# A change to a kernel

A Trainium2 kernel in raw Bass. Each change is traced through the code before it is run; then its result is given, and at the end why.

## The inputs

From the reference program:

~~~python
D_MODEL = 1024
BATCH = 1
SEQ = 1024
DEPTH = 1
SSD_EXPAND = 2
SSD_D_INNER = SSD_EXPAND * D_MODEL
SSD_HEAD_DIM = 64
SSD_N_HEADS = SSD_D_INNER // SSD_HEAD_DIM
SSD_N_GROUPS = 4
SSD_HEADS_PER_GROUP = SSD_N_HEADS // SSD_N_GROUPS
SSD_D_STATE = 128
SSD_CONV_WIDTH = 4
SSD_CHUNK = 128
SSD_CONV_DIM = SSD_D_INNER + 2 * SSD_N_GROUPS * SSD_D_STATE
ATTN_HEAD_DIM = 64
ATTN_N_HEADS = D_MODEL // ATTN_HEAD_DIM
ATTN_N_KV_HEADS = 4
ATTN_REP = ATTN_N_HEADS // ATTN_N_KV_HEADS
ATTN_WINDOW = 128
ATTN_WIDTH = ATTN_N_HEADS * ATTN_HEAD_DIM
KV_WIDTH = ATTN_N_KV_HEADS * ATTN_HEAD_DIM
ROPE_THETA = 10000.0
FFN_D_FF = 2816
FFN_CONV_WIDTH = 3
NORM_EPS = 1e-6
IN_SIZES = (SSD_D_INNER, SSD_CONV_DIM, SSD_N_HEADS, ATTN_WIDTH, KV_WIDTH, KV_WIDTH, D_MODEL, D_MODEL)
IN_PROJ_DIM = sum(IN_SIZES)
kernel_name = "hybrid_ssd_swa_sink_gated_convffn"
~~~

The reference program's inputs, by name, type and shape:

~~~text
x: float32 [1, 1024, 1024]
positions: int32 [1, 1024]
norm_mix_pre_w: float32 [1, 1024]
w_in: float32 [1, 1024, 8736]
ssd_conv_w: float32 [1, 4, 3072]
ssd_conv_b: float32 [1, 3072]
ssd_dt_bias: float32 [1, 32]
ssd_a_log: float32 [1, 32]
ssd_d: float32 [1, 32]
ssd_norm_w: float32 [1, 2048]
ssd_w_out: float32 [1, 2048, 1024]
attn_sinks: float32 [1, 16]
attn_w_out: float32 [1, 1024, 1024]
w_mix_out: float32 [1, 1024, 1024]
norm_mix_post_w: float32 [1, 1024]
norm_ffn_pre_w: float32 [1, 1024]
ffn_w_up: float32 [1, 1024, 5632]
ffn_conv_w: float32 [1, 3, 5632]
ffn_conv_b: float32 [1, 5632]
ffn_w_down: float32 [1, 2816, 1024]
norm_ffn_post_w: float32 [1, 1024]
~~~

## The kernel

This version passes the check below. Parts that the changes do not touch are left out, as marked.

~~~python
from contextlib import ExitStack
import concourse.bass as bass
from concourse import mybir
P = 128
SEQ = 1024
D = 1024
KT = D // P
NT = SEQ // P
HALF = 512
INNER = 2048
NH = 32
NG = 4
HPG = NH // NG
HD = 64
GW = HPG * HD
# ... lines 16 to 18 left out
REP = AH // NG
# ... lines 20 to 25 left out
FF = 2816
FT = FF // P
# ... lines 28 to 41 left out
    for _ in range(count):
# ... lines 43 to 47 left out
TURN = turn_parts(9)
def hybrid_block_kernel(nc, A, out):
    def scratch(name, shape):
        return nc.dram_tensor(name, shape, F32, kind="Internal").ap()
# ... lines 52 to 55 left out
    gate_s = scratch("gate_s", (2 * KT, P, SEQ))
    o_s = scratch("o_s", (KT, P, SEQ))
    y_s = scratch("y_s", (2 * KT, P, SEQ))
    x2_s = scratch("x2_s", (NT, P, D))
    with ExitStack() as whole:
        def hold(ctx, name, shape, dt=F32):
            return ctx.enter_context(nc.sbuf_tensor(name, shape, dt))
        ident = hold(whole, "ident", [P, P])
        consts_done = whole.enter_context(nc.semaphore("consts_done"))
        with ExitStack() as early:
# ... lines 66 to 78 left out
            front(nc, A, rows_s, acs_s, feat_s, tok_s, ident, utri, band, ones, consts_done, u_hi, u_lo,
# ... lines 80 to 88 stand in the diff
    def __enter__(self):
        self.ctx.__enter__()
        return self
    def __exit__(self, *a):
        self.ctx.__exit__(*a)
        self.nc.clear_and_free_semaphores(self.used)
        self.nc.all_engine_barrier()
    def sb(self, name, shape, dt=F32):
        return self.ctx.enter_context(self.nc.sbuf_tensor(f"{self.tag}_{name}", shape, dt))
    def ps(self, name, shape):
        return self.ctx.enter_context(self.nc.psum_tensor(f"{self.tag}_{name}", shape, F32))
    def sem(self, name):
        self.used.append(self.nc.alloc_semaphore(name=f"{self.tag}_{name}"))
        return self.used[-1]
    def sems(self, name, n):
        return [self.sem(f"{name}{i}") for i in range(n)]
    def block(self):
        return self.ctx.enter_context(self.nc.Block())
class Chain:
    def __init__(self, eng, sem, base=0):
        self.eng, self.sem, self.n, self.base = eng, sem, 0, base
# ... lines 110 to 115 left out
def matmul3(pe, dst, s_hi, s_lo, m_hi, m_lo, first, last):
    pe.matmul(dst, s_hi, m_hi, start=first, stop=False)
    pe.matmul(dst, s_hi, m_lo, start=False, stop=False)
    return pe.matmul(dst, s_lo, m_hi, start=False, stop=last)
# ... lines 120 to 128 left out
class Carry:
    def __init__(self, nc, ctx):
        def hold(name, shape, dt=F32):
            return ctx.enter_context(nc.sbuf_tensor(name, shape, dt))
# ... lines 133 to 138 left out
        self.ps = ctx.enter_context(nc.psum_tensor("ps_zg", [P, 2, HALF], F32))
        self.used = []
        def sem(name):
            self.used.append(nc.alloc_semaphore(name=f"carry_{name}"))
            return self.used[-1]
# ... lines 144 to 151 left out
def front(nc, A, rows_s, acs_s, feat_s, tok_s, ident, utri, band, ones, consts_done, u_hi, u_lo,
          dt_v, acs, ea, decay, cdecay, cos_t, sin_t, carry):
    TAPS = 4
    XR = 4
    OR = 4
    W = NT * NH
    with Stage(nc, "fr") as s:
# ... lines 159 to 163 left out
        stat = s.sb("stat", [P, NT, 6])
        r_w = s.sb("r_w", [P, 2, KT, RW], F32R)
        o_t = s.sb("o_t", [P, OR, RW])
        w_raw, w_hi, w_lo = carry.g_raw, carry.g_hi, carry.g_lo
        ps_a = s.ps("ps_a", [P, SEQ])
        ps = (ps_a[:], carry.ps[:].rearrange("p a n -> p (a n)"))
# ... lines 170 to 192 left out
        x_in = s.sems("x_in", XR)
        row_in, sq_done, v_ready, r0_ready, xn_ready = (s.sem(n) for n in "row_in sq_done v_ready r0_ready xn_ready".split())
# ... lines 195 to 198 left out
        stored = s.sems("stored", OR)
# ... lines 200 to 204 left out
        w_in, f_stored, t_stored = s.sems("w_in", 2), s.sems("f_stored", 2), s.sems("t_stored", 2)
        hi_done, lo_done, product_done, tap_done, conv_own, conv_done, silu_done, turned, t_out = (
            s.sem(n) for n in "hi_done lo_done product_done tap_done conv_own conv_done silu_done turned t_out".split())
        block = s.block()
# ... lines 209 to 217 left out
            def load_x(t):
                if t >= XR:
                    sp.wait_ge(t_done, t - XR + 1)
                sp.dma_start(x_t[:, t % XR], x_tiles[t]).then_inc(x_in[t % XR], 16)
# ... lines 222 to 333 left out
            def split(i, j):
                f = 2 * i + j
                act.wait_ge(w_in[j], 16 * (i + 1))
                act.activation(w_hi[:, j], w_raw[:, j], ACT.Copy).then_inc(hi_done, 1)
# ... lines 338 to 440 left out
            def split(i, j):
                f = 2 * i + j
                dve.wait_ge(hi_done, f + 1)
                dve.tensor_tensor(w_lo[:, j], w_raw[:, j], w_hi[:, j].bitcast(F32), ALU.subtract).then_inc(lo_done, 1)
# ... lines 445 to 596 left out
            def turn(f, j, first):
                pe.wait_ge(silu_done, f + 1)
                if first:
                    pe.wait_ge(u_lo_done, NT)
                else:
                    pe.wait_ge(t_out, f)
                for t in range(NT):
                    last = pe.transpose(ps_t[:, t], xc[:, j, t * P:(t + 1) * P], ident[:])
                last.then_inc(turned, 1)
# ... lines 606 to 662 left out
def mixers(nc, A, rows_s, acs_s, feat_s, tok_s, gate_s, o_s, y_s, ident, utri, band, u_hi, u_lo,
           dt_v, acs, ea, decay, cdecay, cos_t, sin_t, carry):
    R2 = HD // 2
    with Stage(nc, "mx") as s:
        z_hi, z_lo, g_raw, g_hi, g_lo = carry.z_hi, carry.z_lo, carry.g_raw, carry.g_hi, carry.g_lo
        g_out = s.sb("g_out", [P, 2, HALF])
        x_in = s.sb("x_in", [P, 2, GW])
# ... lines 670 to 684 left out
        y_t = s.sb("y_t", [P, 2, 4, P])
        stat = s.sb("stat", [P, 6])
# ... lines 687 to 702 left out
        p_t = s.sb("p_t", [P, REP, 2, P])
# ... lines 704 to 707 left out
        ps_s = s.ps("ps_s", [P, 2, 2, 2 * P])
# ... lines 709 to 714 left out
        rows_in, norm_in, step_in = s.sem("rows_in"), s.sem("norm_in"), s.sems("step_in", 2)
# ... lines 716 to 721 left out
        gated, sq_done, v_ready, r0_ready, yn_ready, y_turned, y_out = (
            s.sem(n) for n in "gated sq_done v_ready r0_ready yn_ready y_turned y_out".split())
        rotated, qk_turned, q_ready, scored, masked, max_ready, exp_done, sink_done, p_turned, p_ready, pv_done, o_ready, o_turned, o_out = (
            s.sem(n) for n in "rotated qk_turned q_ready scored masked max_ready exp_done sink_done p_turned p_ready pv_done o_ready o_turned o_out".split())
        dve_own, pool_own, act_own = s.sem("dve_own"), s.sem("pool_own"), s.sem("act_own")
        block = s.block()
# ... lines 728 to 839 left out
        def _(act):
# ... lines 841 to 863 left out
            def group(g, first, last):
                for c in range(NT):
                    j, n = c % 2, NT * g + c
                    opening = first and c == 0
# ... lines 868 to 887 left out
                    keys = P if c == 0 else 2 * P
# ... lines 889 to 896 left out
                    act.activation(g_out[:, j], ps_g[:], ACT.Copy).then_inc(gate_out, 1)
                    act.wait_ge(gate_out, n + 1)
                    act.dma_start(gate_s[4 * g + c // 2, :, j * HALF:(j + 1) * HALF], g_out[:, j]).then_inc(g_stored[j], 16)
# ... lines 900 to 917 stand in the diff
                group(g, False, False)
            group(NG - 1, False, True)
            outputs(NG - 1, NT - 1, False)
            for sems in (g_stored, y_stored, o_stored):
# ... lines 922 to 924 left out
        def _(dve):
# ... lines 926 to 939 left out
            def group(g, first, last):
# ... lines 941 to 945 left out
                for c in range(NT):
                    j, n = c % 2, NT * g + c
                    opening = first and c == 0
# ... lines 949 to 965 left out
                    keys, start = (P, 1) if c == 0 else (2 * P, 0 if j else 1)
# ... lines 967 to 1027 left out
        def _(pe):
            def gate(g, c, ks, opening):
                j, w = c % 2, (c // 2) % 2
                if ks[0] == 0:
                    pe.wait_ge(g_lo_done, 4 * g + c // 2 + 1)
                    if not opening:
                        pe.wait_ge(gate_out, NT * g + c)
                for k in ks:
                    last = matmul3(pe, ps_g[:], g_hi[:, w, k], g_lo[:, w, k], u_hi[:, k, j * HALF:(j + 1) * HALF],
                                   u_lo[:, k, j * HALF:(j + 1) * HALF], k == 0, k == KT - 1)
                if ks[-1] == KT - 1:
                    last.then_inc(gate_done, 1)
# ... lines 1040 to 1079 left out
            def group(g, first, last_group):
                for c in range(NT):
                    j, n = c % 2, NT * g + c
                    opening = first and c == 0
# ... lines 1084 to 1103 left out
                    keys = P if c == 0 else 2 * P
                    for r in range(REP):
                        lo = (r % 2) * HD
# ... lines 1107 to 1134 left out
            with pe.Fori(1, NG - 1) as g:
                group(g, False, False)
# ... lines 1137 to 1349 stand in the diff
    PB = 2 * NBK
# ... lines 1351 to 1360 stand in the diff
        w_hi = at("w_hi", 72, [P, 2, KT, P], F32R)
        w_lo = at("w_lo", 80, [P, 2, KT, P], F32R)
# ... lines 1363 to 1371 stand in the diff
        e_hi = at("e_hi", 184, [P, EARLY, HALF], F32R)
        e_lo = at("e_lo", 194, [P, EARLY, HALF], F32R)
        cw = at("cw", 204, [P, FT, 2, TAPS + 1])
        d_f = xc[:, 0].rearrange("p (j n) -> p j n", j=2)
        f_post = xc[:, 1]
        ssq = at("ssq", 204.75, [P, 2, TH, KT])
        v, r0, tmp, r = (at(n, 205 + i / 16, [P, 2, TH]) for i, n in enumerate(("v", "r0", "tmp", "r")))
# ... lines 1379 to 1389 stand in the diff
        product_done, tap_done, tap_own, conv_done, gelu_done, ff_done = (
            s.sem(n) for n in "product_done tap_done tap_own conv_done gelu_done ff_done".split())
        post_in, x2_in, late_in, out_stored, late_stored = (
            s.sem(n) for n in "post_in x2_in late_in out_stored late_stored".split())
        block_used, f_hi_done, f_lo_done, f_out, f_turned, t_out = (
            s.sem(n) for n in "block_used f_hi_done f_lo_done f_out f_turned t_out".split())
        fsq_done, fv_ready, ln_done, fr0_ready, out_ready, down_own = (
            s.sem(n) for n in "fsq_done fv_ready ln_done fr0_ready out_ready down_own".split())
# ... lines 1398 to 1405 stand in the diff
                return early[:, k].rearrange("p (a n) -> p a n", a=2)
            if k < FT - 1:
# ... lines 1408 to 1412 left out
        def crossed(q):
            return q in (0, PAIRS - 1, PAIRS)
        def block_of(q, p):
            return (p // 2, p % 2) if crossed(q) else (p % NBK, p // NBK)
# ... lines 1417 to 1423 stand in the diff
            if h:
                return product(0, t)
            k = 2 * KT + 2 * t if t < 3 else KT
            return ff[:, k:k + 2, 0:HALF].rearrange("p a (b c) -> p a b c", b=4)
        def row_tile(ap):
# ... lines 1429 to 1438 stand in the diff
                    sp.wait_ge(h_ready, t - 1)
                sp.dma_start(x_t[:, t % 2], x_tiles[t]).then_inc(x_in[t % 2], 16)
            def load_down(m):
# ... lines 1442 to 1468 stand in the diff
            sp.wait_ge(ff_done, FT)
            sp.dma_start(f_post, A["ffn_post_row"].partition_broadcast(P)).then_inc(post_in, 16)
            for m in range(8, 2 * PAIRS * PB):
# ... lines 1472 to 1474 left out
                sp.dma_start(row_tile(out_tiles[TH + t]), product(1, t)).then_inc(late_stored, 16)
# ... lines 1476 to 1481 stand in the diff
            for j in range(2):
                pool.wait_ge(stored[j], 16 * NT // 2)
            pool.wait_ge(f_lo_done, FT)
            for t in range(TH):
                pool.dma_start(residual(0, t), row_tile(x2_s[t])).then_inc(x2_in, 16)
            for t in range(TH):
                pool.wait_ge(out_ready, t + 1)
                pool.dma_start(row_tile(out_tiles[t]), product(0, t)).then_inc(out_stored, 16)
            pool.wait_ge(out_stored, 16 * TH)
            for t in range(TH):
                pool.dma_start(residual(1, t), row_tile(x2_s[TH + t])).then_inc(late_in, 16)
        @block.scalar
        def _(act):
            def rstd(t, n, src_ap, junk_ap):
                act.activation(junk_ap, src_ap, ACT.Square, accum_out=stat[:, n, t, 0:1]).then_inc(sq_done, 1)
                act.wait_ge(v_ready, 2 * t + n + 1)
                act.activation(stat[:, n, t, 2:3], stat[:, n, t, 1:2], ACT.Ln).then_inc(act_own, 1)
                act.wait_ge(act_own, 2 * t + n + 1)
                act.activation(stat[:, n, t, 3:4], stat[:, n, t, 2:3], ACT.Exp, scale=-0.5).then_inc(r0_ready, 1)
            def split_h(t):
# ... lines 1502 to 1514 stand in the diff
                    act.wait_ge(ff_done, k + 1)
                act.activation(down_part(True, k), ff_of(h, k), ACT.Copy).then_inc(f_hi_done, 1)
# ... lines 1517 to 1519 left out
            def pair(i, first):
# ... lines 1521 to 1536 left out
            def copy_out(q, j):
# ... lines 1538 to 1543 left out
                act.activation(d_f[:, j], ps_d(q, j), ACT.Copy).then_inc(f_out, 1)
            def root(h):
                act.wait_ge(fv_ready, h + 1)
# ... lines 1547 to 1570 stand in the diff
            pair(0, True)
            with act.Fori(1, FT - 1) as i:
                pair(i, False)
# ... lines 1574 to 1623 left out
        def _(dve):
# ... lines 1625 to 1628 left out
            def rstd(t, n):
                dve.wait_ge(sq_done, 2 * t + n + 1)
                dve.tensor_scalar(stat[:, n, t, 1:2], stat[:, n, t, 0:1], 1.0 / D, EPS, ALU.mult, ALU.add).then_inc(v_ready, 1)
                dve.wait_ge(r0_ready, 2 * t + n + 1)
                newton(dve, own, stat[:, n, t, 3:4], stat[:, n, t, 1:2], stat[:, n, t, 4:5], stat[:, n, t, 5:6])
            def split_h(t):
                dve.wait_ge(h_hi_done, t + 1)
# ... lines 1636 to 1646 stand in the diff
                dve.wait_ge(f_hi_done, h * FT + k + 1)
                dve.tensor_tensor(down_part(False, k), ff_of(h, k), down_part(True, k).bitcast(F32),
                                  ALU.subtract).then_inc(f_lo_done, 1)
# ... lines 1650 to 1662 left out
            def pair(i):
# ... lines 1664 to 1667 left out
            def to_tokens(f):
# ... lines 1669 to 1672 left out
                place = ff[:, h * KT + f % KT, 0:HALF].rearrange("p (t c) -> p t c", c=P)
                dve.tensor_tensor(place, ps_f[:, j], f_post[:, (f % KT) * P:(f % KT + 1) * P].unsqueeze(1).to_broadcast([P, TH, P]),
                                  ALU.mult).then_inc(t_out, 1)
            def down_rstd(h):
# ... lines 1677 to 1682 left out
                do(dve.tensor_scalar(tmp[:, h], tmp[:, h], -0.5, 1.5, ALU.mult, ALU.add))
                do(dve.tensor_tensor(r[:, h], r0[:, h], tmp[:, h], ALU.mult))
# ... lines 1685 to 1711 stand in the diff
            i = FT - 1
# ... lines 1713 to 1760 left out
        def _(pe):
            def turn(t):
                pe.wait_ge(h_ready, t + 1)
                if t:
                    pe.wait_ge(h_lo_done, t)
                for k in range(KT):
                    last = pe.transpose(ps_t[:, k], y_t[:, t % 3, k * P:(k + 1) * P], ident[:])
# ... lines 1768 to 1774 stand in the diff
                    last.then_inc(mix_done, 1)
            def up(j, h, ks=range(KT)):
                for k in ks:
                    last = matmul3(pe, ps[:, SLOT[j], h * HALF:(h + 1) * HALF], w_hi[:, j, k], w_lo[:, j, k],
                                   h_hi[:, k, h * HALF:(h + 1) * HALF], h_lo[:, k, h * HALF:(h + 1) * HALF],
                                   k == 0, k == KT - 1)
                return last
            def turn_down(f):
# ... lines 1783 to 1785 left out
                    pe.wait_ge(fsq_done, f - 1)
# ... lines 1787 to 1811 stand in the diff
            pe.wait_ge(h_lo_done, NT)
            for j in range(2):
                up(j, 1).then_inc(product_done, 1)
# ... lines 1815 to 1821 stand in the diff
            for q in range(2 * PAIRS):
                if q == 1:
                    pe.wait_ge(conv_done, 2 * FT)
                if q >= 2:
                    pe.wait_ge(f_out, 2 * q - 2)
# ... lines 1827 to 1833 stand in the diff
                        n = k - BLK[b][0]
                        last = matmul3(pe, ps_d(q, j).rearrange("p (a n) -> p a n", a=2), w_hi[:, m % 2, n], w_lo[:, m % 2, n],
                                       down_part(True, k), down_part(False, k), k == 0, k == FT - 1)
# ... lines 1837 to 1844 left out
def lay_out(x, positions, norm_mix_pre_w, w_in, ssd_conv_w, ssd_conv_b, ssd_dt_bias, ssd_a_log, ssd_d,
# ... lines 1846 to 1856 left out
    w_up = ffn_w_up[0].reshape(D, 2, FT, P).transpose(0, 2, 1, 3).reshape(D, 2 * FF)
# ... lines 1858 to 1876 left out
        "w_attn_out": tiles(attn_w_out[0], P),
# ... lines 1878 to 1880 left out
        "w_up": tiles(w_up, P),
# ... lines 1882 to 1898 left out
~~~

## The check

Each version is built for the chip and then run in the instruction-level simulator with its race detector on. The run must end, and the outputs must be finite and agree with the reference within bounds. A version can fail by a data race, a semaphore race, a deadlock, NaN or inf, wrong values, a read of memory that it has not written, or a refusal by the build. The simulator fills memory that was never written with NaN and refuses most reads of bytes that still belong to an earlier tile.

## Change 1, to the kernel above

~~~diff
--- before.py
+++ after.py
@@ -80,9 +80,7 @@
                   dt_v, acs, ea, decay, cdecay, cos_t, sin_t, carry)
             mixers(nc, A, rows_s, acs_s, feat_s, tok_s, gate_s, o_s, y_s, ident, utri, band, u_hi, u_lo,
                    dt_v, acs, ea, decay, cdecay, cos_t, sin_t, carry)
-        with nc.sbuf_tensor("merged", [P, KT, SEQ], F32, side="right") as merged:
-            merge(nc, A, gate_s, o_s, y_s, merged)
-            back(nc, A, merged, x2_s, out, ident)
+        late(nc, A, gate_s, o_s, y_s, x2_s, out, ident)
 class Stage:
     def __init__(self, nc, tag):
         self.nc, self.tag, self.ctx, self.used = nc, tag, ExitStack(), []
@@ -900,18 +898,18 @@
                     if c == NT - 1 and not last:
                         for k in range(4, KT):
                             split_z(g + 1, k)
+                    act.wait_ge(p_turned, n + 1)
+                    if not opening:
+                        act.wait_ge(pv_done, n)
+                    b = keys // P
+                    act.activation(p_t[:, :, 0:b], ps_s[:].rearrange("p a b (k n) -> p (a b) k n", n=P)[:, :, 0:b],
+                                   ACT.Copy).then_inc(p_ready, 1)
                     act.wait_ge(gated, n + 1)
                     act.activation(silu[:], y1[:], ACT.Square, accum_out=stat[:, 0:1]).then_inc(sq_done, 1)
                     act.wait_ge(v_ready, n + 1)
                     act.activation(stat[:, 2:3], stat[:, 1:2], ACT.Ln).then_inc(act_own, 1)
                     act.wait_ge(act_own, n + 1)
                     act.activation(stat[:, 3:4], stat[:, 2:3], ACT.Exp, scale=-0.5).then_inc(r0_ready, 1)
-                    act.wait_ge(p_turned, n + 1)
-                    if not opening:
-                        act.wait_ge(pv_done, n)
-                    b = keys // P
-                    act.activation(p_t[:, :, 0:b], ps_s[:].rearrange("p a b (k n) -> p (a b) k n", n=P)[:, :, 0:b],
-                                   ACT.Copy).then_inc(p_ready, 1)
             act.preload_act_table_set("natural_log_exp_and_others")
             group(0, True, False)
             with act.Fori(1, NG - 1) as g:
@@ -1137,213 +1135,7 @@
             group(NG - 1, False, True)
             values(NG - 1, NT - 1)
             turn_outputs(NG - 1, NT - 1, False)
-def merge(nc, A, gate_s, o_s, y_s, merged):
-    RING = 3
-    with Stage(nc, "mg") as s:
-        w_raw = s.sb("w_raw", [P, 2, KT, P])
-        w_hi = s.sb("w_hi", [P, 2, KT, P], F32R)
-        w_lo = s.sb("w_lo", [P, 2, KT, P], F32R)
-        src = s.sb("src", [P, RING, SEQ])
-        o_hi = s.sb("o_hi", [P, KT, SEQ], F32R)
-        o_lo = s.sb("o_lo", [P, KT, SEQ], F32R)
-        y_hi = s.sb("y_hi", [P, KT, SEQ], F32R)
-        y_lo = s.sb("y_lo", [P, KT, SEQ], F32R)
-        sig = s.sb("sig", [P, 2, SEQ])
-        ps = s.ps("ps", [P, 2, SEQ])
-        w_in, s_in, sig_in = s.sems("w_in", 2), s.sems("s_in", RING), s.sems("sig_in", 2)
-        w_hi_done, w_lo_done, s_hi_done, s_lo_done, sig_done, scaled, out_done, block_used = (
-            s.sem(n) for n in "w_hi_done w_lo_done s_hi_done s_lo_done sig_done scaled out_done block_used".split())
-        block = s.block()
-        PAIRS = KT // 2
-        EARLY_USES = [len(range(a, KT, RING)) for a in range(RING)]
-        LATE_USES = [EARLY_USES[a] + (PAIRS if a < 2 else 0) for a in range(RING)]
-        def ssd_blocks(i):
-            return ((0, 0), (1, 0), (0, 1), (1, 1)) if i is START else ((0, 0), (0, 1), (1, 0), (1, 1))
-        START = "first pair"
-        def number(i):
-            return 0 if i is START else i
-        @block.sync
-        def _(sp):
-            def load_sig(T_next, place, gate_tile):
-                sp.wait_ge(out_done, T_next - 1)
-                sp.dma_start(sig[:, place], gate_s[gate_tile]).then_inc(sig_in[place], 16)
-            def load_ssd(i, q, p):
-                j, b = ssd_blocks(i)[p]
-                sp.wait_ge(w_lo_done, q - 1)
-                sp.dma_start(w_raw[:, p % 2], A["w_ssd_out"][4 * number(i) + (2 * j + b)]).then_inc(w_in[p % 2], 16)
-            def attn_pair(i):
-                for j in range(2):
-                    f = 2 * i + j
-                    sp.wait_ge(w_lo_done, f + 1)
-                    sp.dma_start(w_raw[:, j], A["w_attn_out"][f + 2]).then_inc(w_in[j], 16)
-                    load_sig(f + 2, j, f + (2 + KT))
-            for j in range(2):
-                sp.dma_start(w_raw[:, j], A["w_attn_out"][j]).then_inc(w_in[j], 16)
-            for j in range(2):
-                sp.dma_start(sig[:, j], gate_s[KT + j]).then_inc(sig_in[j], 16)
-            with sp.Fori(0, PAIRS - 1) as i:
-                attn_pair(i)
-            for j in range(2):
-                load_ssd(START, KT + j, j)
-                load_sig(KT + j, j, j)
-            for i in (START,):
-                for p in range(2, 4):
-                    load_ssd(i, KT + p, p)
-                for p in range(2):
-                    load_ssd(1, KT + 4 + p, p)
-                    load_sig(KT + 2 + p, p, 2 + p)
-            def ssd_pair(i):
-                for p in range(4):
-                    nxt = (i, p + 2) if p < 2 else (i + 1, p - 2)
-                    load_ssd(nxt[0], KT + 4 * i + p + 2, nxt[1])
-                    if p % 2:
-                        j = p // 2
-                        load_sig(KT + 2 * i + j + 2, j, 2 * i + j + 2)
-            with sp.Fori(1, PAIRS - 1) as i:
-                ssd_pair(i)
-            for p in range(2, 4):
-                load_ssd(PAIRS - 1, KT + 4 * (PAIRS - 1) + p, p)
-        @block.gpsimd
-        def _(pool):
-            for n in range(KT):
-                if n >= RING:
-                    pool.wait_ge(s_lo_done, n - RING + 1)
-                pool.dma_start(src[:, n % RING], o_s[n]).then_inc(s_in[n % RING], 16)
-            with pool.Fori(0, PAIRS) as i:
-                for a in range(2):
-                    pool.wait_ge(s_lo_done, 2 * i + (KT + a - 1))
-                    pool.dma_start(src[:, a], y_s[2 * i + a]).then_inc(s_in[a], 16)
-            for m in range(KT):
-                n = 2 * KT + m
-                pool.wait_ge(s_lo_done, n - 1 if m < RING else n - RING + 1)
-                pool.dma_start(src[:, m % RING], y_s[KT + m]).then_inc(s_in[m % RING], 16)
-        @block.scalar
-        def _(act):
-            def split_w(use, slot):
-                act.wait_ge(w_in[slot], 16 * (use + 1))
-                act.activation(w_hi[:, slot], w_raw[:, slot], ACT.Copy).then_inc(w_hi_done, 1)
-            def split_s(dst, k, slot, use):
-                act.wait_ge(s_in[slot], 16 * (use + 1))
-                act.activation(dst[:, bass.ds(k, 1)].rearrange("p a n -> p (a n)"), src[:, slot], ACT.Copy).then_inc(s_hi_done, 1)
-            def sigmoid(pair_no, j):
-                act.wait_ge(sig_in[j], 16 * (pair_no + 1))
-                act.activation(sig[:, j], sig[:, j], ACT.Sigmoid).then_inc(sig_done, 1)
-            def attn_pair(i):
-                for j in range(2):
-                    sigmoid(i, j)
-                    split_s(y_hi, 2 * i + j, j, EARLY_USES[j] + i)
-                    act.wait_ge(block_used, 2 * i + j + 1)
-                    split_w(i + 1, j)
-            def ssd_pair(i, last):
-                for p in range(4):
-                    if p in (0, 2):
-                        sigmoid(PAIRS + number(i), p // 2)
-                    if i is START and p < 2:
-                        for m in range(4 * p, 4 * p + 4):
-                            split_s(o_hi, m, m % RING, LATE_USES[m % RING] + m // RING)
-                    if not (last and p >= 2):
-                        act.wait_ge(block_used, KT + 4 * number(i) + p + 1)
-                        split_w(PAIRS + 2 * number(i) + (p + 2) // 2, p % 2)
-            split_w(0, 0)
-            for n in range(KT):
-                split_s(o_hi, n, n % RING, n // RING)
-                if n == 0:
-                    split_w(0, 1)
-            with act.Fori(0, PAIRS) as i:
-                attn_pair(i)
-            ssd_pair(START, False)
-            with act.Fori(1, PAIRS - 1) as i:
-                ssd_pair(i, False)
-            ssd_pair(PAIRS - 1, True)
-        @block.vector
-        def _(dve):
-            def split_w(q, slot):
-                dve.wait_ge(w_hi_done, q + 1)
-                dve.tensor_tensor(w_lo[:, slot], w_raw[:, slot], w_hi[:, slot].bitcast(F32), ALU.subtract).then_inc(w_lo_done, 1)
-            def split_s(n, hi, lo, k, slot):
-                at = lambda t: t[:, bass.ds(k, 1)].rearrange("p a n -> p (a n)")
-                dve.wait_ge(s_hi_done, n + 1)
-                dve.tensor_tensor(at(lo), src[:, slot], at(hi).bitcast(F32), ALU.subtract).then_inc(s_lo_done, 1)
-            def tile_of(f):
-                return merged[:, bass.ds(f, 1)].rearrange("p a n -> p (a n)")
-            def attn_pair(i):
-                for j in range(2):
-                    f = 2 * i + j
-                    split_s(KT + f, y_hi, y_lo, f, j)
-                    dve.wait_ge(sig_done, f + 1)
-                    dve.wait_ge(block_used, f + 1)
-                    dve.tensor_tensor(tile_of(f), sig[:, j], ps[:, j], ALU.mult).then_inc(out_done, 1)
-                    split_w(f + 2, j)
-            def ssd_pair(i, last):
-                for p in range(4):
-                    q = KT + 4 * number(i) + p
-                    if i is START and p < 2:
-                        for m in range(4 * p, 4 * p + 4):
-                            split_s(2 * KT + m, o_hi, o_lo, m, m % RING)
-                    j, b = ssd_blocks(i)[p]
-                    if b:
-                        f = 2 * number(i) + j
-                        dve.wait_ge(sig_done, KT + f + 1)
-                        dve.wait_ge(block_used, q + 1)
-                        dve.tensor_tensor(sig[:, j], sig[:, j], ps[:, j], ALU.mult).then_inc(scaled, 1)
-                        dve.wait_ge(scaled, f + 1)
-                        dve.tensor_tensor(tile_of(f), tile_of(f), sig[:, j], ALU.add).then_inc(out_done, 1)
-                    if not (last and p >= 2):
-                        split_w(q + 2, p % 2)
-            split_w(0, 0)
-            for n in range(KT):
-                split_s(n, o_hi, o_lo, n, n % RING)
-                if n == 0:
-                    split_w(1, 1)
-            with dve.Fori(0, PAIRS) as i:
-                attn_pair(i)
-            ssd_pair(START, False)
-            with dve.Fori(1, PAIRS - 1) as i:
-                ssd_pair(i, False)
-            ssd_pair(PAIRS - 1, True)
-        @block.tensor
-        def _(pe):
-            def part(j, slot, k, hi, lo, h, first, last):
-                return matmul3(pe, ps[:, j, h * HALF:(h + 1) * HALF], w_hi[:, slot, k], w_lo[:, slot, k],
-                               hi[:, k, h * HALF:(h + 1) * HALF], lo[:, k, h * HALF:(h + 1) * HALF], first, last)
-            for k in range(KT):
-                for j in range(2):
-                    if k == 0:
-                        pe.wait_ge(w_lo_done, j + 1)
-                    if j == 0:
-                        pe.wait_ge(s_lo_done, k + 1)
-                    for h in range(2):
-                        last = part(j, j, k, o_hi, o_lo, h, k == 0, k == KT - 1)
-                    if k == KT - 1:
-                        last.then_inc(block_used, 1)
-            with pe.Fori(1, PAIRS) as i:
-                for j in range(2):
-                    f = 2 * i + j
-                    pe.wait_ge(w_lo_done, f + 1)
-                    pe.wait_ge(out_done, f - 1)
-                    for h in range(2):
-                        for k in range(KT):
-                            last = part(j, j, k, o_hi, o_lo, h, k == 0, k == KT - 1)
-                    last.then_inc(block_used, 1)
-            def ssd_pair(i):
-                for p, (j, b) in enumerate(ssd_blocks(i)):
-                    q = KT + 4 * number(i) + p
-                    hi, lo = (o_hi, o_lo) if b else (y_hi, y_lo)
-                    if not b:
-                        pe.wait_ge(out_done, KT + 2 * number(i) + j - 1)
-                    pe.wait_ge(w_lo_done, q + 1)
-                    if i is START and p == 0:
-                        pe.wait_ge(s_lo_done, 2 * KT)
-                    for k in range(KT):
-                        if i is START and p == 2:
-                            pe.wait_ge(s_lo_done, 2 * KT + k + 1)
-                        for h in range(2):
-                            last = part(j, p % 2, k, hi, lo, h, b == 0 and k == 0, b == 1 and k == KT - 1)
-                    last.then_inc(block_used, 1)
-            ssd_pair(START)
-            with pe.Fori(1, PAIRS) as i:
-                ssd_pair(i)
-def back(nc, A, merged, x2_s, out, ident):
+def late(nc, A, gate_s, o_s, y_s, x2_s, out, ident):
     TAPS = 3
     BLK = ((0, 5), (5, 6), (11, 6), (17, 5))
     NBK = len(BLK)
@@ -1351,10 +1143,11 @@
     PAIRS = KT // 2
     TH = NT // 2
     EARLY = BLK[0][1]
+    MERGE = 3 * KT
     LATE = 17408
-    with Stage(nc, "bk") as s:
+    with Stage(nc, "lt") as s:
         def at(name, kb, shape, dt=F32):
-            return nc.alloc_sbuf_tensor_at(f"bk_{name}", shape, dt, offset=LATE + int(kb * 1024))
+            return nc.alloc_sbuf_tensor_at(f"lt_{name}", shape, dt, offset=LATE + int(kb * 1024))
         h_hi = at("h_hi", 0, [P, KT, SEQ], F32R)
         h_lo = at("h_lo", 32, [P, KT, SEQ], F32R)
         w_raw = at("w_raw", 64, [P, 2, KT, P])
@@ -1363,9 +1156,11 @@
         m_hi = at("m_hi", 88, [P, KT, D], F32R)
         m_lo = at("m_lo", 120, [P, KT, D], F32R)
         y_t = at("y_t", 152, [P, 3, D])
+        sig = at("sig", 164, [P, 2, SEQ])
         post = at("post", 164, [P, D])
         pre = at("pre", 168, [P, D])
         stat = at("stat", 172, [P, 2, NT, 6])
+        merged = at("merged", 174.75, [P, KT, SEQ])
         x_t = merged[:, 0:2]
         ff = at("ff", 88, [P, FT, SEQ])
         xc = at("xc", 176, [P, 2, SEQ])
@@ -1379,11 +1174,14 @@
         ps = s.ps("ps", [P, 3, D])
         ps_t = s.ps("ps_t", [P, KT, P])
         ps_f = ps_t[:].rearrange("p (j t) n -> p j t n", j=2)
-        junk = ps[:, 2, 0:HALF]
-        SLOT = (2, 0)
-        rows_in, m_in, x_in, stored = s.sem("rows_in"), s.sems("m_in", 5), s.sems("x_in", 2), s.sems("stored", 2)
-        s_hi_done, s_lo_done, m_hi_done, m_lo_done, mix_done, sq_done, v_ready, r0_ready = (
-            s.sem(n) for n in "s_hi_done s_lo_done m_hi_done m_lo_done mix_done sq_done v_ready r0_ready".split())
+        junk = ps[:, 1, 0:HALF]
+        SLOT = (1, 2)
+        s_in, sig_in = s.sems("s_in", 3), s.sems("sig_in", 2)
+        s_hi_done, s_lo_done, sig_done, merge_done, scaled, out_done, o_free = (
+            s.sem(n) for n in "s_hi_done s_lo_done sig_done merge_done scaled out_done o_free".split())
+        rows_in, m_in, x_in, stored = s.sem("rows_in"), s.sems("m_in", 3), s.sems("x_in", 2), s.sems("stored", 2)
+        c_hi_done, c_lo_done, m_hi_done, m_lo_done, mix_done, sq_done, v_ready, r0_ready = (
+            s.sem(n) for n in "c_hi_done c_lo_done m_hi_done m_lo_done mix_done sq_done v_ready r0_ready".split())
         y_ready, x2_ready, h_ready, turned, h_hi_done, h_lo_done, act_own, dve_own = (
             s.sem(n) for n in "y_ready x2_ready h_ready turned h_hi_done h_lo_done act_own dve_own".split())
         cw_in, w_in, w_hi_done, w_lo_done = s.sem("cw_in"), s.sems("w_in", 2), s.sem("w_hi_done"), s.sem("w_lo_done")
@@ -1398,8 +1196,13 @@
         block = s.block()
         x_tiles = A["x"].rearrange("(t p) d -> t p d", p=P)
         out_tiles = out.rearrange("(t p) d -> t p d", p=P)
-        def m_raw(k):
-            return w_raw[:, k % 5].rearrange("p k n -> p (k n)") if k % 5 < 2 else y_t[:, k % 5 - 2]
+        def merge_w(n):
+            return A["w_attn_out"][n] if n < KT else A["w_ssd_out"][2 * (n % KT) + n // KT - 1]
+        def operand(n):
+            hi, lo = (m_hi, m_lo) if n // KT == 1 else (h_hi, h_lo)
+            return hi[:, n % KT], lo[:, n % KT]
+        def mix_slot(t):
+            return (t + 2) % 3
         def down_part(hi, k):
             early, whole, ring = (e_hi, h_hi, w_hi) if hi else (e_lo, h_lo, w_lo)
             if k < EARLY:
@@ -1417,7 +1220,7 @@
         def ends(q, j):
             return PB if j else (PB - 1 if crossed(q) else NBK)
         def ps_d(q, j):
-            return ps[:, 0 if q % 2 else 1, j * HALF:(j + 1) * HALF]
+            return ps[:, 2 if q % 2 else 0, j * HALF:(j + 1) * HALF]
         def product(h, t):
             return ff[:, h * KT:(h + 1) * KT, t * P:(t + 1) * P].rearrange("p (a b) c -> p a b c", a=2)
         def residual(h, t):
@@ -1429,10 +1232,20 @@
             return ap.rearrange("p (a b c) -> p a b c", a=2, b=4)
         @block.sync
         def _(sp):
+            def load_merge(n):
+                if n >= 2:
+                    sp.wait_ge(w_lo_done, n - 1)
+                sp.dma_start(w_raw[:, n % 2], merge_w(n)).then_inc(w_in[n % 2], 16)
+            def load_sig(n):
+                if n >= 2:
+                    sp.wait_ge(out_done, n - 1)
+                sp.dma_start(sig[:, n % 2], gate_s[KT + n if n < KT else n % KT]).then_inc(sig_in[n % 2], 16)
             def load_mix(k):
-                if k >= 5:
-                    sp.wait_ge(m_lo_done, k - 4)
-                sp.dma_start(m_raw(k), A["w_mix"][:, k]).then_inc(m_in[k % 5], 16)
+                if k < 3:
+                    sp.wait_ge(s_lo_done, MERGE - 2 + k)
+                else:
+                    sp.wait_ge(m_lo_done, k - 2)
+                sp.dma_start(y_t[:, k % 3], A["w_mix"][:, k]).then_inc(m_in[k % 3], 16)
             def load_x(t):
                 if t >= 2:
                     sp.wait_ge(stored[t % 2], 16 * (t // 2))
@@ -1442,27 +1255,33 @@
                 q, p = m // PB, m % PB
                 b, j = block_of(q, p)
                 k0, n = BLK[b]
-                sp.wait_ge(w_lo_done, 2 * FT + m - 1)
+                sp.wait_ge(w_lo_done, MERGE + 2 * FT + m - 1)
                 sp.dma_start(w_raw[:, m % 2, 0:n], A["w_down"][2 * (q % PAIRS) + j, :, k0:k0 + n]).then_inc(w_in[m % 2], 16)
-            for k in range(5):
-                load_mix(k)
+            for n in range(2):
+                load_merge(n)
+            for n in range(2):
+                load_sig(n)
+            for n in range(2, MERGE):
+                if n >= 2 * KT:
+                    load_mix(n - 2 * KT)
+                load_merge(n)
+                load_sig(n)
+            for j in range(2):
+                sp.wait_ge(w_lo_done, MERGE - 1 + j)
+                sp.dma_start(w_raw[:, j], A["w_up"][j]).then_inc(w_in[j], 16)
+            sp.wait_ge(c_lo_done, 2)
+            for t in range(2):
+                load_x(t)
+            sp.wait_ge(out_done, MERGE)
             sp.dma_start(post[:], A["mix_post_row"].partition_broadcast(P)).then_inc(rows_in, 16)
             sp.dma_start(pre[:], A["ffn_pre_row"].partition_broadcast(P)).then_inc(rows_in, 16)
-            sp.wait_ge(s_lo_done, 2)
-            for t in range(2):
-                load_x(t)
-            for k in range(5, KT):
-                load_mix(k)
-            sp.wait_ge(s_lo_done, KT)
+            sp.wait_ge(c_lo_done, KT)
             sp.dma_start(cw[:], A["ffn_conv"]).then_inc(cw_in, 16)
-            for j in range(2):
-                sp.wait_ge(m_lo_done, 6 + j)
-                sp.dma_start(w_raw[:, j], A["w_up"][j]).then_inc(w_in[j], 16)
             for t in range(2, NT):
                 load_x(t)
             with sp.Fori(0, FT - 1) as i:
                 for j in range(2):
-                    sp.wait_ge(w_lo_done, 2 * i + j + 1)
+                    sp.wait_ge(w_lo_done, 2 * i + (MERGE + j + 1))
                     sp.dma_start(w_raw[:, j], A["w_up"][2 * i + (j + 2)]).then_inc(w_in[j], 16)
             for m in range(8):
                 load_down(m)
@@ -1476,6 +1295,10 @@
             sp.wait_ge(late_stored, 16 * TH)
         @block.gpsimd
         def _(pool):
+            for n in range(MERGE):
+                if n >= 3:
+                    pool.wait_ge(s_lo_done, n - 2)
+                pool.dma_start(y_t[:, n % 3], o_s[n] if n < KT else y_s[n - KT]).then_inc(s_in[n % 3], 16)
             for t in range(NT):
                 pool.wait_ge(x2_ready, t + 1)
                 pool.dma_start(x2_s[t], x_t[:, t % 2]).then_inc(stored[t % 2], 16)
@@ -1502,13 +1325,13 @@
                 act.wait_ge(turned, t + 1)
                 act.activation(h_hi[:, :, t * P:(t + 1) * P], ps_t[:], ACT.Copy).then_inc(h_hi_done, 1)
             def split_up(i, j):
-                act.wait_ge(w_in[j], 16 * (i + 1))
+                act.wait_ge(w_in[j], 16 * (i + (MERGE // 2 + 1)))
                 act.activation(w_hi[:, j], w_raw[:, j], ACT.Copy).then_inc(w_hi_done, 1)
             def split_down(m):
                 n = BLK[block_of(m // PB, m % PB)[0]][1]
                 if m >= 2:
                     act.wait_ge(block_used, m - 1)
-                act.wait_ge(w_in[m % 2], 16 * (FT + m // 2 + 1))
+                act.wait_ge(w_in[m % 2], 16 * (MERGE // 2 + FT + m // 2 + 1))
                 act.activation(w_hi[:, m % 2, 0:n], w_raw[:, m % 2, 0:n], ACT.Copy).then_inc(w_hi_done, 1)
             def split_ff(h, k):
                 if h == 0 and (k < EARLY or k == FT - 1):
@@ -1547,24 +1370,55 @@
                 act.activation(tmp[:, h], v[:, h], ACT.Ln).then_inc(ln_done, 1)
                 act.wait_ge(ln_done, h + 1)
                 act.activation(r0[:, h], tmp[:, h], ACT.Exp, scale=-0.5).then_inc(fr0_ready, 1)
+            def split_merge(n):
+                act.wait_ge(w_in[n % 2], 16 * (n // 2 + 1))
+                act.activation(w_hi[:, n % 2], w_raw[:, n % 2], ACT.Copy).then_inc(w_hi_done, 1)
+            def split_src(n):
+                act.wait_ge(s_in[n % 3], 16 * (n // 3 + 1))
+                act.activation(operand(n)[0], y_t[:, n % 3], ACT.Copy).then_inc(s_hi_done, 1)
+            def sigmoid(n):
+                act.wait_ge(sig_in[n % 2], 16 * (n // 2 + 1))
+                act.activation(sig[:, n % 2], sig[:, n % 2], ACT.Sigmoid).then_inc(sig_done, 1)
+            def split_mix(k):
+                act.wait_ge(m_in[k % 3], 16 * (k // 3 + 1))
+                act.activation(m_hi[:, k], y_t[:, k % 3], ACT.Copy).then_inc(m_hi_done, 1)
+            def split_merged(k):
+                act.wait_ge(out_done, 2 * KT + k + 1)
+                act.wait_ge(o_free, k + 1)
+                act.activation(h_hi[:, k], merged[:, k], ACT.Copy).then_inc(c_hi_done, 1)
+            split_merge(0)
+            split_src(0)
+            split_merge(1)
+            for n in range(1, KT):
+                split_src(n)
+            for n in range(2 * KT):
+                sigmoid(n)
+                split_src(KT + n)
+                act.wait_ge(merge_done, n + 1)
+                split_merge(n + 2)
+            for n in range(2 * KT, MERGE - 1):
+                sigmoid(n)
+                split_mix(n - 2 * KT)
+                act.wait_ge(merge_done, n + 1)
+                if n + 2 < MERGE:
+                    split_merge(n + 2)
+            sigmoid(MERGE - 1)
+            split_mix(KT - 1)
             act.preload_act_table_set("natural_log_exp_and_others")
+            split_up(0, 0)
             for k in range(KT):
-                act.activation(h_hi[:, k], merged[:, k], ACT.Copy).then_inc(s_hi_done, 1)
-                act.wait_ge(m_in[k % 5], 16 * (k // 5 + 1))
-                act.activation(m_hi[:, k], m_raw(k), ACT.Copy).then_inc(m_hi_done, 1)
+                split_merged(k)
+            split_up(0, 1)
             for t in range(NT):
                 act.wait_ge(mix_done, t + 1)
                 if t >= 3:
                     act.wait_ge(turned, t - 2)
-                rstd(t, 0, ps[:, t % 3], y_t[:, t % 3])
-                if t in (3, 4):
-                    split_up(0, t - 3)
+                rstd(t, 0, ps[:, mix_slot(t)], y_t[:, t % 3])
+                if t:
+                    split_h(t - 1)
                 act.wait_ge(x2_ready, t + 1)
                 rstd(t, 1, x_t[:, t % 2], y_t[:, t % 3])
-                if t >= 2:
-                    split_h(t - 2)
-            for t in (NT - 2, NT - 1):
-                split_h(t)
+            split_h(NT - 1)
             act.wait_ge(cw_in, 16)
             for j in range(2):
                 act.wait_ge(stored[j], 16 * NT // 2)
@@ -1636,11 +1490,11 @@
                 dve.tensor_tensor(h_lo[:, :, t * P:(t + 1) * P], ps_t[:], h_hi[:, :, t * P:(t + 1) * P].bitcast(F32),
                                   ALU.subtract).then_inc(h_lo_done, 1)
             def split_up(i, j):
-                dve.wait_ge(w_hi_done, 2 * i + j + 1)
+                dve.wait_ge(w_hi_done, 2 * i + (MERGE + j + 1))
                 dve.tensor_tensor(w_lo[:, j], w_raw[:, j], w_hi[:, j].bitcast(F32), ALU.subtract).then_inc(w_lo_done, 1)
             def split_down(m):
                 n = BLK[block_of(m // PB, m % PB)[0]][1]
-                dve.wait_ge(w_hi_done, 2 * FT + m + 1)
+                dve.wait_ge(w_hi_done, MERGE + 2 * FT + m + 1)
                 dve.tensor_tensor(w_lo[:, m % 2, 0:n], w_raw[:, m % 2, 0:n], w_hi[:, m % 2, 0:n].bitcast(F32),
                                   ALU.subtract).then_inc(w_lo_done, 1)
             def split_ff(h, k):
@@ -1685,27 +1539,67 @@
             def output(h, t):
                 dve.scalar_tensor_tensor(product(h, t), product(h, t), r[:, h, t:t + 1], residual(h, t), ALU.mult,
                                          ALU.add).then_inc(out_ready, 1)
-            for k in range(KT):
-                dve.wait_ge(s_hi_done, k + 1)
-                dve.tensor_tensor(h_lo[:, k], merged[:, k], h_hi[:, k].bitcast(F32), ALU.subtract).then_inc(s_lo_done, 1)
+            def split_merge(n):
+                dve.wait_ge(w_hi_done, n + 1)
+                dve.tensor_tensor(w_lo[:, n % 2], w_raw[:, n % 2], w_hi[:, n % 2].bitcast(F32), ALU.subtract).then_inc(w_lo_done, 1)
+            def split_src(n):
+                hi, lo = operand(n)
+                dve.wait_ge(s_hi_done, n + 1)
+                dve.tensor_tensor(lo, y_t[:, n % 3], hi.bitcast(F32), ALU.subtract).then_inc(s_lo_done, 1)
+            def split_mix(k):
                 dve.wait_ge(m_hi_done, k + 1)
-                dve.tensor_tensor(m_lo[:, k], m_raw(k), m_hi[:, k].bitcast(F32), ALU.subtract).then_inc(m_lo_done, 1)
+                dve.tensor_tensor(m_lo[:, k], y_t[:, k % 3], m_hi[:, k].bitcast(F32), ALU.subtract).then_inc(m_lo_done, 1)
+            def split_merged(k):
+                dve.wait_ge(c_hi_done, k + 1)
+                dve.tensor_tensor(h_lo[:, k], merged[:, k], h_hi[:, k].bitcast(F32), ALU.subtract).then_inc(c_lo_done, 1)
+            def gate(n):
+                f, j = n % KT, n % 2
+                dve.wait_ge(sig_done, n + 1)
+                if n < MERGE - 1:
+                    dve.wait_ge(merge_done, n + 1)
+                else:
+                    dve.wait_ge(o_free, KT)
+                if n < KT:
+                    dve.tensor_tensor(merged[:, f], sig[:, j], ps[:, j], ALU.mult).then_inc(out_done, 1)
+                else:
+                    dve.tensor_tensor(sig[:, j], sig[:, j], ps[:, j], ALU.mult).then_inc(scaled, 1)
+                    dve.wait_ge(scaled, n - KT + 1)
+                    dve.wait_ge(out_done, n - KT + 1)
+                    dve.tensor_tensor(merged[:, f], merged[:, f], sig[:, j], ALU.add).then_inc(out_done, 1)
+            split_merge(0)
+            split_src(0)
+            split_merge(1)
+            for n in range(1, KT):
+                split_src(n)
+            for n in range(2 * KT):
+                split_src(KT + n)
+                gate(n)
+                split_merge(n + 2)
+            for n in range(2 * KT, MERGE - 1):
+                split_mix(n - 2 * KT)
+                gate(n)
+                if n + 2 < MERGE:
+                    split_merge(n + 2)
+            split_mix(KT - 1)
+            split_up(0, 0)
+            for k in range(KT - 1):
+                split_merged(k)
+            gate(MERGE - 1)
+            split_merged(KT - 1)
+            split_up(0, 1)
             dve.wait_ge(rows_in, 32)
             for t in range(NT):
                 j, y = t % 2, y_t[:, t % 3]
                 rstd(t, 0)
-                dve.scalar_tensor_tensor(y, ps[:, t % 3], stat[:, 0, t, 5:6], post[:], ALU.mult, ALU.mult).then_inc(y_ready, 1)
+                dve.scalar_tensor_tensor(y, ps[:, mix_slot(t)], stat[:, 0, t, 5:6], post[:], ALU.mult, ALU.mult).then_inc(y_ready, 1)
                 dve.wait_ge(y_ready, t + 1)
                 dve.wait_ge(x_in[j], 16 * (t // 2 + 1))
                 dve.tensor_tensor(x_t[:, j], x_t[:, j], y, ALU.add).then_inc(x2_ready, 1)
-                if t in (3, 4):
-                    split_up(0, t - 3)
+                if t:
+                    split_h(t - 1)
                 rstd(t, 1)
                 dve.scalar_tensor_tensor(y, x_t[:, j], stat[:, 1, t, 5:6], pre[:], ALU.mult, ALU.mult).then_inc(h_ready, 1)
-                if t >= 2:
-                    split_h(t - 2)
-            for t in (NT - 2, NT - 1):
-                split_h(t)
+            split_h(NT - 1)
             dve.wait_ge(cw_in, 16)
             with dve.Fori(0, FT - 1) as i:
                 pair(i)
@@ -1768,7 +1662,7 @@
                 last.then_inc(turned, 1)
             def mix(t, k):
                 for h in range(2):
-                    last = matmul3(pe, ps[:, t % 3, h * HALF:(h + 1) * HALF], h_hi[:, k, t * P:(t + 1) * P],
+                    last = matmul3(pe, ps[:, mix_slot(t), h * HALF:(h + 1) * HALF], h_hi[:, k, t * P:(t + 1) * P],
                                    h_lo[:, k, t * P:(t + 1) * P], m_hi[:, k, h * HALF:(h + 1) * HALF],
                                    m_lo[:, k, h * HALF:(h + 1) * HALF], k == 0, k == KT - 1)
                 if k == KT - 1:
@@ -1787,25 +1681,55 @@
                 for t in range(TH):
                     last = pe.transpose(ps_f[:, f % 2, t], d_f[:, f % 2, t * P:(t + 1) * P], ident[:])
                 last.then_inc(f_turned, 1)
+            def merge(n, k, h):
+                hi, lo = operand(n - n % KT + k)
+                return matmul3(pe, ps[:, n % 2, h * HALF:(h + 1) * HALF], w_hi[:, n % 2, k], w_lo[:, n % 2, k],
+                               hi[:, h * HALF:(h + 1) * HALF], lo[:, h * HALF:(h + 1) * HALF], k == 0, k == KT - 1)
             for k in range(KT):
-                pe.wait_ge(s_lo_done, k + 1)
-                pe.wait_ge(m_lo_done, k + 1)
-                for t in range(2):
-                    mix(t, k)
-            for t in range(2, NT):
+                for n in range(2):
+                    if k == 0:
+                        pe.wait_ge(w_lo_done, n + 1)
+                    if n == 0:
+                        pe.wait_ge(s_lo_done, k + 1)
+                    for h in range(2):
+                        last = merge(n, k, h)
+                    if k == KT - 1:
+                        last.then_inc(merge_done, 1)
+            for n in range(2, MERGE - 1):
+                pe.wait_ge(w_lo_done, n + 1)
+                pe.wait_ge(out_done, n - 1)
+                if n % KT == 0:
+                    pe.wait_ge(s_lo_done, n + KT)
+                for h in range(2):
+                    for k in range(KT):
+                        last = merge(n, k, h)
+                last.then_inc(merge_done, 1)
+            pe.wait_ge(w_lo_done, MERGE)
+            pe.wait_ge(out_done, MERGE - 2)
+            for k in range(KT):
+                for h in range(2):
+                    last = merge(MERGE - 1, k, h)
+                last.then_inc(o_free, 1)
+            for t in range(NT):
+                if t == 1:
+                    pe.wait_ge(out_done, MERGE - 1)
+                if t == 2:
+                    pe.wait_ge(out_done, MERGE)
                 if t >= 3:
                     pe.wait_ge(y_ready, t - 2)
                 for k in range(KT):
+                    if t == 0:
+                        pe.wait_ge(c_lo_done, k + 1)
+                        pe.wait_ge(m_lo_done, k + 1)
                     mix(t, k)
-                turn(t - 2)
+                if t:
+                    turn(t - 1)
             pe.wait_ge(y_ready, 6)
-            pe.wait_ge(w_lo_done, 1)
+            pe.wait_ge(w_lo_done, MERGE + 1)
             pe.wait_ge(h_lo_done, TH)
-            up(0, 0, range(0, 4))
-            turn(NT - 2)
-            up(0, 0, range(4, KT))
+            up(0, 0)
             pe.wait_ge(y_ready, 7)
-            pe.wait_ge(w_lo_done, 2)
+            pe.wait_ge(w_lo_done, MERGE + 2)
             up(1, 0, range(0, 5))
             turn(NT - 1)
             up(1, 0, range(5, KT))
@@ -1815,7 +1739,7 @@
             with pe.Fori(1, FT) as i:
                 for j in range(2):
                     f = 2 * i + j
-                    pe.wait_ge(w_lo_done, f + 1)
+                    pe.wait_ge(w_lo_done, f + (MERGE + 1))
                     pe.wait_ge(conv_done, f - 1)
                     up(j, 0)
                     up(j, 1).then_inc(product_done, 1)
@@ -1827,7 +1751,7 @@
                 for p in range(PB):
                     m = PB * q + p
                     b, j = block_of(q, p)
-                    pe.wait_ge(w_lo_done, 2 * FT + m + 1)
+                    pe.wait_ge(w_lo_done, MERGE + 2 * FT + m + 1)
                     for k in range(BLK[b][0], sum(BLK[b])):
                         if q % PAIRS == 0 and j == 0:
                             pe.wait_ge(f_lo_done, FT * (q // PAIRS) + k + 1)
~~~

### Trace

1. The hunks in order.
 - `hybrid_block_kernel`: `merge` and `back`, with the right-side `merged`, become one `late` call.
 - mixers, scalar: the `p_t` copy (`p_turned`, `pv_done`, `p_ready`) moves ahead of the `gated` norm chain.
 - `merge` is deleted; `MERGE = 24`; stage tag `lt`.
 - Memory: `sig` at 164 KiB, `merged` at 174.75, `junk` in slot 1, `SLOT = (1, 2)`, `m_in` 3 deep, new `s_in sig_in sig_done merge_done scaled out_done o_free c_*`.
 - Helpers `merge_w`, `operand`, `mix_slot`; `ps_d` uses slots 2 and 0.
 - sync, gpsimd, scalar, vector and tensor get merge loops; `w_hi_done` and `w_lo_done` counts shift by 24.

2. Mixers order. Does scalar now wait on something that needs its own later work? `p_turned` comes from tensor after `exp_done`, which is issued above. The `r0_ready` chain now follows `p_ready`. Vector's and tensor's bodies there are in left-out lines. For a cycle, `p_turned` for n would have to need `r0_ready` of n; previously `gated` of n came first. The moved lines keep their counts, and no printed line makes such a link.

3. Bytes. `merged` at 174.75 KiB takes 32 KiB, to 206.75; with LATE = 17 KiB the end is 223.75, or 229120 bytes against 229376. It fits. `stat` at 172 is 2·8·6·4 = 384 bytes, ending at 172.375. `sig` is 164 to 172 and shares bytes with `post` and `pre`. `x_t` is `merged[:, 0:2]`, 174.75 to 182.75. `cw` at 204 needs 22·2·4·4 = 704 bytes, to 204.6875, inside `merged` tile 7 (202.75 to 206.75). `y_t` is 152 to 164. `m_hi` and `m_lo` are 88 to 152. `late` runs after `early` closes, as `back` did, and the merge scratch is gone. The `Stage` exit of mx has a barrier, and its stores are waited for there.

4. Merge tensor products. `operand(n)` for n < 8 is o into `h`; n 8..15 is y half 0 into `m`; n 16..23 is y half 1 into `h`. Sources are `o_s[n]` for n < 8, then `y_s[n-8]`. `merge_w(n)`: n = 8+f gives `w_ssd_out[2f]`; n = 16+f gives `2f+1`. The old code used index `4i + 2j + b`, i.e. 2f + b, with b = 0 on y tiles 0..7. These match. The gates: `gate_s[KT+n]` for n < 8, `gate_s[n % 8]` later, as before.

5. Is `h_hi` overwritten by y half 1 while o is still read? Scalar in the loop does `split_src(KT+n)` for n 0..15. n = 8 writes `h_hi[0]` and follows `wait_ge(merge_done, 8)` from iteration 7, so all o groups (0..7) are finished. Vector writes `h_lo[0]` after `s_hi_done` ≥ 17, which follows that. Closed. `m_hi` is first written at n = 0 and tensor reads it for n = 8 after `s_lo_done` ≥ 16. For n = 16 the wait is `s_lo_done` ≥ 24. Good.

6. `m_hi` overwritten by the mix weights: `split_mix(0)` runs at n = 16, after `merge_done` ≥ 16, so groups 0..15 have ended. Closed. `load_mix(0)` into `y_t[0]` waits `s_lo_done` ≥ 22, which is source 21 in slot 0 (21 % 3 = 0). k = 1 needs 23 (22 % 3 = 1), k = 2 needs 24 (23 % 3 = 2). k = 3 waits `m_lo_done` ≥ 1, right. The gpsimd loads of `y_t` number 24, and every slot is consumed eight times. `m_in[k%3]` count k//3+1 is right.

7. Does sync deadlock? At n = 16: `load_mix(0)` needs `s_lo_done` 22, which vector does at loop index 13 (source 21). Loaded so far are weights up to 15, and sig up to 15. Vector reaches index 13 with `split_merge(14)` and gate 12 done; these need no weight 16. k = 1 at n = 17 needs source 22, vector index 14, needing gate 13 and `split_merge(15)`: available. `load_merge(17)` waits `w_lo_done` ≥ 16, `load_sig(17)` waits `out_done` ≥ 16, meaning gate 15, whose group needs weight 15. n = 18: `load_mix(2)` needs 24, before gate 15. n = 23: `load_mix(7)` waits `m_lo_done` ≥ 5; vector `split_mix(4)` is at loop n = 20; needs gate 19, `split_merge(21)`. Weight 21 was loaded at n = 21. Closed. `load_sig(23)` waits `out_done` ≥ 22, gate 21, group 21. Fine.

8. Scalar against vector. Scalar `split_merge(n+2)` overwrites `w_hi[n%2]` after `merge_done` ≥ n+1, and vector's `w_lo` write follows `w_hi_done`. Scalar's next `sigmoid(n+1)` writes the slot loaded after gate n-1. PSUM: tensor group n waits `out_done` ≥ n-1, i.e. gate n-2 has read `ps[:, n%2]`. Closed. Gates 8..23 write `merged[f]` after waiting `out_done` ≥ n-KT+1, from 16 groups back at most. Group 23 increments `o_free` for each k, so `merge_done` ends at 23, and gate 23 uses `o_free` ≥ 8.

9. `split_merged(k)` rewrites `h_hi[k]`, with `o_free` ≥ k+1 and `out_done` ≥ 17+k. Tile 7 needs `out_done` 24, gate 23. Vector: `split_merged` 0..6, `gate(23)`, then 7. Scalar k = 7 waits for gate 23, and vector's gate does not wait on scalar's k = 7. In vector, `split_up(0, 0)` precedes; it needs `w_hi_done` ≥ 25. Scalar `split_up(0, 0)` waits `w_in[0]` ≥ 16·13; sync waits `w_lo_done` ≥ 23 for j = 0. But `w_hi[0]` is written by that split: slot 0 was last read by group 22. Scalar's n = 22 iteration waited `merge_done` ≥ 23. Closed. `split_up(0, 1)` needs `w_hi[1]` free of group 23: `split_merged(7)` waited `o_free` ≥ 8. Closed. `w_up[1]` raw waits `w_lo_done` ≥ 24.

10. Are the increments ordered for a shared semaphore? `s_in` slot loads wait `s_lo_done` ≥ n-2, source n-3, so one load per semaphore is in flight. `w_in`, `sig_in` and `m_in` alike. `rows_in` is waited for at its total.

11. `post` over `sig`: sync waits `out_done` ≥ 24, so every gate has read `sig`. `x_t` over `merged[0:2]`: sync waits `c_lo_done` ≥ 2, after scalar's and vector's reads. Sync then waits `out_done` 24, and vector does not need rows until later. `cw` waits `c_lo_done` ≥ 8, so `merged[7]` is done. `load_x(2)` waits `stored`.

12. The sigmoid table: Sigmoid runs, then the preload of the log/exp set after it; the earlier set's loads are left to the build, as in old `merge`. Could scalar's `sigmoid(23)` hold? It needs `load_sig(23)`, `out_done` ≥ 22. Fine.

13. Mix tensor. mix slots: t = 0→2, 1→0, 2→1, 3→2. Slot 0's last merge group is 22, gate 22 gives `out_done` 23; t = 1 waits `out_done` ≥ 23. Slot 1: group 23, t = 2 waits 24. Slot 2 was unused. Tensor t = 0 waits `c_lo_done` 1..8, which needs gate 23, needing `o_free`, already issued. t ≥ 3 waits `y_ready` ≥ t-2, which freed the slot of t-3. Closed.

14. `turn(t-1)` in iteration t waits `h_ready` ≥ t, then for t-1 ≥ 1 `h_lo_done` ≥ t-1. Tensor t = 1: mix(1), then turn(0). Vector t = 0: rstd, y, x2, rstd, h_ready. At t = 1 vector first does `rstd(1, 0)`, `y_ready`, x add, then `split_h(0)`. Scalar t = 1: `mix_done` 2, `rstd(1,0)`, whose junk is `y_t[1]`, then `split_h(0)` waits `turned` 1. Tensor issues mix(1) before turn(0). No cycle. Scalar t ≥ 3 waits `turned` ≥ t-2, i.e. turn(t-3), freeing `y_t`. `y_t[0..2]` for t = 0..2 held mix raw weights: `rstd(0,0)` junk writes `y_t[0]` while vector `split_mix(6)` reads it; `mix_done` 1 needs `m_lo_done` 8. Closed. `x_t` at t = 1 waits `x_in`.

15. Up phase. `up(0, 0)` writes `ps` slot 1 half 0; slot 1 held mix t = 2 and t = 5, freed by `y_ready` ≥ 6. `up(1, 0)` writes slot 2, which held t = 0, 3, 6, freed by `y_ready` ≥ 7. t = 7 sits in slot 0, unused by up until `ps_d`. `up(0,0)` reads `h_hi[:, :, 0:512]`, tokens t 0..3, and `h_lo_done` ≥ 4. turn(6) ran in iteration t = 7. turn(7) needs `h_ready` 8, without tensor work after. `junk` is in slot 1, and its uses are in left-out lines; the old junk was in slot 2, then `SLOT[0]`, so the relation to `SLOT[0]` is kept. `ps_d` q even formerly used slot 1, the slot free of up; now slot 0, again the free one; q odd formerly slot 0 = `SLOT[1]`, now 2 = `SLOT[1]`. Consistent.

16. Shifted counts: `split_up` `w_in[j]` is 16·(i+13): 12 merge loads per slot precede. `w_lo_done` in sync's Fori is 2i+j+25, and `split_down` uses 24+44+m+1. `load_down` 24+44+m-1. Scalar's `split_down` w_in is 12+22+m//2+1. All fit. The Fori trips depend on left-out `pair` lines, which use `split_up` and `product_done`, unshifted.

17. `ff` (88 to 176) and `xc` (176 to 192) overlap `merged`/`x_t`; `ff` covers 174.75 to 176, now part of `x_t[0]`, and `e_hi` at 184 to 194 overlies old `merged`. Is `x_t` read late by the gpsimd store? Scalar waits `stored[j]` ≥ 64 before the pairs, and the first `xc`/`ff` writers follow scalar's or vector's chain. Vector's first `xc` write follows `product_done` and scalar's work in left-out lines. The old `merged` was right-allocated, ending at the top, so its `x_t` began near 175 or 176 as well and met the same guard. `ff` tile 21 begins at 172 and covers `stat`, as before. `ssq`, `v`, `r0` at 204.75 to 206 lie over `merged[7]`, dead by then.

18. Forecast: every new slot, bank and count has a line that orders it. The riskiest access is `split_merged(k)` overwriting `h_hi[k]` under the last merge group; `act.wait_ge(o_free, k + 1)` closes it, with `c_hi_done` carrying it to vector. Residual doubt lies in the left-out scalar lines of mixers and of `pair`. The version is expected to pass.

Verdict before the run: it passes the check (chance of passing: 77 in 100).

### Result

The version passed the check. It also gave the right result on a Trainium2 chip.

## Why change 1 passed

A near version deadlocked:

~~~text
DeadlockException: Deadlock detected!
simulate(): machine quiescent with 7 timeline(s) still parked — deadlock:
  Core 0: ACT waits for SP, SP waits for DVE, DVE waits for ACT.
  The program has branches, so an instruction said to be still to come may never run.
  Core 0: ACT is stuck at I-9684 (Activation, kernel.py:1386): lt_m_in0 (Sem114) is 0 and must be >= 16. SP I-9231 (DMACopy, kernel.py:1248) would add 16, but comes 1 instruction after I-9229, where SP is stuck; 2 more instructions would add to it.
[cut]
~~~

From that version to this one:

~~~diff
--- before.py
+++ after.py
@@ -1263,10 +1263,8 @@
                 load_sig(n)
             for n in range(2, MERGE):
+                if n >= 2 * KT:
+                    load_mix(n - 2 * KT)
                 load_merge(n)
                 load_sig(n)
-                if n >= 2 * KT + 2:
-                    load_mix(n - 2 * KT - 2)
-            for k in range(KT - 2, KT):
-                load_mix(k)
             for j in range(2):
                 sp.wait_ge(w_lo_done, MERGE - 1 + j)
@@ -1558,5 +1556,8 @@
                 f, j = n % KT, n % 2
                 dve.wait_ge(sig_done, n + 1)
-                dve.wait_ge(merge_done, n + 1)
+                if n < MERGE - 1:
+                    dve.wait_ge(merge_done, n + 1)
+                else:
+                    dve.wait_ge(o_free, KT)
                 if n < KT:
                     dve.tensor_tensor(merged[:, f], sig[:, j], ps[:, j], ALU.mult).then_inc(out_done, 1)
@@ -1710,6 +1711,4 @@
                     last = merge(MERGE - 1, k, h)
                 last.then_inc(o_free, 1)
-            pe.wait_ge(o_free, KT)
-            pe.nop().then_inc(merge_done, 1)
             for t in range(NT):
                 if t == 1:
~~~

The easiest place to break is the order on the sync queue where `load_mix` joins the merge loads. Vector runs `split_mix(n - 2 * KT)` before `gate(n)`, so gate 16 needs mix tile 0, which scalar reads after `act.wait_ge(m_in[k % 3], 16 * (k // 3 + 1))`. `load_sig(18)` waits `out_done` ≥ 17, which gate 16 gives.

The near version issued `load_mix(0)` at n = 18, after `load_sig(18)`. So sync waits for vector's gate 16, vector for `m_hi_done`, and scalar for `lt_m_in0`, which "is 0 and must be >= 16". The message names that cycle, and says SP's I-9231 comes after I-9229, where SP is stuck; I-9229 is likely the `out_done` wait.

Here `if n >= 2 * KT:` puts `load_mix(k)` before `load_merge(16 + k)`. Ahead of it stands at most `load_sig(15 + k)`, which needs gate 13 + k. Its own wait for k ≥ 3, `m_lo_done` ≥ k - 2, needs `split_mix(k - 3)`, before gate 13 + k. No cycle remains. The rule comes from the code and the message: a queue blocked on a wait cannot issue a later load that the waited event needs.

The trace in hindsight. Step 7 decided it, but only in part: it ran the loads' waits and found no cycle, without stating that `split_mix` precedes `gate` on vector, the link that broke the near version. Step 18 named `split_merged` as riskiest instead.

Step 8: "from 16 groups back at most" is too loose; `out_done` ≥ n - KT + 1 is gate n - 8, eight back. Step 17: "204.75 to 206" is false; `r` starts at 205 + 3/16 KiB and takes 32 bytes, ending near 205.22. In the same step "`xc` (176 to 192)" is false; its two tiles of 4 KiB end at 184, where `e_hi` begins.

Steps 2, 16 and 17 rested partly on left-out lines; the old `x_t` place "near 175 or 176" and step 12's table loading were guesses. The passing run settles the mixers and `pair` doubts for this check, and the chip run gave the right result.

To carry over. When prefetches for a later phase are woven into a load queue whose other loads wait on the consumer, check for each one that no earlier wait on that queue needs an event that comes after its own use.
